# A change to a kernel

A Trainium2 kernel in raw Bass. Each change is traced through the code before it is run; then its result is given, and at the end why.

## The inputs

From the reference program:

~~~python
D_MODEL = 1024
BATCH = 1
SEQ = 1024
DEPTH = 1
GRID_W = 64
CTX_LEN = 256
A_HEAD_DIM = 64
A_HEADS = D_MODEL // A_HEAD_DIM
A_WIDTH = A_HEADS * A_HEAD_DIM
A_DECAY_LORA = 64
A_ICLR_LORA = 64
A_CONV = 3
R_QK_DIM = 256
R_HEADS = D_MODEL // R_QK_DIM
R_V_DIM = 2 * R_QK_DIM
R_QK_WIDTH = R_HEADS * R_QK_DIM
R_V_WIDTH = R_HEADS * R_V_DIM
R_CHUNK = 128
ROPE_BASE = 10000.0
NORM_EPS = 1e-6
A_GN_EPS = 64e-5
R_GN_EPS = 1e-5
L2_EPS = 1e-12
IN_SIZES = (3 * A_WIDTH, A_WIDTH, 2 * A_DECAY_LORA, 2 * A_ICLR_LORA,
            R_QK_WIDTH, R_QK_WIDTH, R_V_WIDTH, R_V_WIDTH, D_MODEL, D_MODEL)
N_IN = sum(IN_SIZES)
_first_inputs = first_inputs
_narrow_inputs = first_inputs
MIX_WIDTH = D_MODEL
ATTN_HEADS = 4
QK_HEAD_DIM = 64
V_HEAD_DIM = 2 * QK_HEAD_DIM
ATTN_WIDTH = ATTN_HEADS * V_HEAD_DIM
QK_WIDTH = ATTN_HEADS * 2 * QK_HEAD_DIM
ROT_DIM = QK_HEAD_DIM // 4
ROPE_THETA = 500000.0
QBLOCK = 128
RNN_WIDTH = MIX_WIDTH - ATTN_WIDTH
RNN_HEADS = 8
RNN_CONV_WIDTH = 4
def setup_inputs(seed=0):
    out = dict(first_inputs(seed))
    for name, value in second_inputs(seed + 1).items():
        if name != "x":
            out[name + "_2"] = value
    return out
def setup_inputs(seed=0):
    import zlib
    import numpy as np
    out = dict(_drawn_inputs(seed))
    spreads = {}
    factors = {}
    for name, (base, spread) in spreads.items():
        noise = np.random.default_rng([zlib.crc32(name.encode()), seed]).standard_normal(out[name].shape)
        drawn = base * np.exp(spread * noise) if base else spread * noise
        out[name] = jnp.asarray(drawn.astype(out[name].dtype))
    for name, factor in factors.items():
        out[name] = (out[name] * factor).astype(out[name].dtype)
    return out
~~~

## The kernel

This version passes the check below. Parts that the changes do not touch are left out, as marked.

~~~python
from contextlib import ExitStack
import numpy as np
import concourse.bass as bass
from concourse import mybir
F32 = mybir.dt.float32
F32R = mybir.dt.float32r
I32 = mybir.dt.int32
ALU = mybir.AluOpType
ACT = mybir.ActivationFunctionType
AX = mybir.AxisListType
P = 128
D = 1024
# ... lines 13 to 37 left out
    def done(self, ins):
        self.n += 1
        ins.then_inc(self.sem, 1)
        return ins
    def wait(self, back=0):
        self.eng.wait_ge(self.sem, self.it * self.per + (self.base + self.n - back))
# ... lines 44 to 51 left out
class Ring:
    def __init__(self, nc, ctx):
        self.nc, self.uses = nc, 0
        sem = lambda n: ctx.enter_context(nc.semaphore(n))
# ... lines 56 to 105 left out
        done = self.hi_part if k != self.order[-1] else self.hi_done
# ... lines 107 to 129 left out
    mm = nc.tensor.matmul(dst, a[0], b[0], start=start, stop=False)
# ... lines 131 to 151 left out
def norm_inputs(nc, G, ring, xT, ada_w, w_first, u, uhl):
    MS, MT, CA, SP, SQ = 16, 24, 2 * HALF, TA // 2, TA // 4
    with ExitStack() as ctx:
        sb = lambda n, s: ctx.enter_context(nc.sbuf_tensor(n, s, F32))
        sem = lambda n: ctx.enter_context(nc.semaphore(n))
# ... lines 157 to 173 left out
        with nc.Block() as block:
# ... lines 175 to 218 left out
            def _(pe):
# ... lines 220 to 229 left out
                def ada(m, bank, groups, w, k):
                    pe.wait_ge(ada_in[m % NA], 16 * (m // NA + 1))
                    for n, g in enumerate(groups):
                        mm = nc.tensor.matmul(ps[32 * g:32 * g + 32, bank, 0:w], cond[:, k], aw[:, m % NA, n * w:(n + 1) * w], start=k == 0, stop=k == KT - 1)
                    mm.then_inc(ada_used, 1)
                def turn(tiles, bank, n):
                    pe.wait_ge(line_out, n)
                    for j in range(tiles):
                        mm = nc.tensor.transpose(ps[:, bank, j * P:(j + 1) * P], lines[n - 1][:, j * P:(j + 1) * P], ident)
# ... lines 239 to 247 left out
            def _(dve):
# ... lines 249 to 261 left out
                def row(m0, tiles, bank, n):
                    m1 = m0 + 4 * tiles
                    dve.wait_ge(turned, n)
                    s.done(nc.vector.tensor_tensor(
                        mod[:, m0:m1, :].rearrange("p (g j) a -> p g j a", g=4),
                        ps[:, bank, 0:tiles * P].rearrange("p (j g c) -> p g j c", j=tiles, g=4)[:, :, :, 0:2],
# ... lines 268 to 290 left out
    at = lambda n: n * TA
# ... lines 292 to 300 left out
def project(nc, G, ring, u, uhl, w_in, w_rv, w_lora, proj, v_tok, X):
# ... lines 302 to 328 left out
    START, at = [], 27
# ... lines 330 to 338 left out
    with ExitStack() as ctx:
        sb = lambda n, s: ctx.enter_context(nc.sbuf_tensor("pr_" + n, s, F32))
        sem = lambda n: ctx.enter_context(nc.semaphore("pr_" + n))
# ... lines 342 to 354 left out
        der, half = sb("der", [P, 4, 16]), sb("half", [P, 1])
# ... lines 356 to 361 left out
        def names(part):
# ... lines 363 to 367 left out
            for d in range(2):
                dve += [f"{e}{d}" for e in ("L", "mid", "c", "cm")]
# ... lines 370 to 378 left out
        with nc.Block() as block:
# ... lines 380 to 464 left out
            def _(pe):
                mmul = nc.tensor.matmul
# ... lines 467 to 488 left out
                def lora(n, y):
                    i, part = UNITS[n]
                    t0, w = PARTS[part]
                    for x in range(2):
                        r = slice(64 * x, 64 * x + 64)
                        mm = mmul(ps[:, 6 + x, 0:w], wl[r, y], lo[r, y, t0:t0 + w], start=True, stop=True)
                        did("pe", mm, n, f"{'wa'[y]}{x}")
                def heads(bank, src, w):
                    return mmul(ps[:, bank, 0:w], K("heads64"), src[:, 0:w], start=True, stop=True)
                def portion(n, p):
# ... lines 499 to 512 left out
                    elif p == 2:
                        was("act", pe, n, "w1")
                        lora(n, 1)
                    elif p == 3:
# ... lines 517 to 519 left out
                    elif p == 8 and part < 2:
                        was("dve", pe, n, "bon")
                        did("pe", heads(7, bon, w), n, "bon")
                for j in range(NJ):
# ... lines 524 to 527 left out
                    elif j >= NB:
# ... lines 529 to 532 left out
            def _(act):
# ... lines 534 to 550 left out
                def portion(n, p):
# ... lines 552 to 561 left out
                    elif p == 1:
# ... lines 563 to 567 left out
                        for x in range(2):
                            was("act", act, n, f"w{x}")
                            did("act", A(mK[x][:, 0:w], mK[x][:, 0:w], ACT.Identity, scale=-W_DECAY / 2, bias=half[:, 0:1]), n, f"lw{x}")
                    elif p == 2:
                        was("dve", act, n, "ck")
                        did("act", A(kk[:, 0:w], k_[:, 0:w], ACT.Square, scale=PC("k_k", i)), n, "sq")
                    elif p == 3:
# ... lines 575 to 577 left out
                    elif p == 4:
# ... lines 579 to 583 left out
                    elif p == 5:
# ... lines 585 to 589 left out
                    elif p == 6 and x_part:
# ... lines 591 to 621 left out
            def _(dve):
# ... lines 623 to 649 left out
                def decay(n, x):
# ... lines 651 to 656 left out
                    did("dve", V.tensor_tensor_scan(c, chunk[:, 0:w], lw, 0.0, ALU.mult, ALU.add), n, f"L{x}")
                    was("dve", dve, n, f"L{x}")
# ... lines 659 to 673 left out
                def queries(n, x):
# ... lines 675 to 679 left out
                    if part < 2:
                        did("dve", V.tensor_tensor(AR[x][:, 0:nt, 1], AR[x][:, 0:nt, 1], by(r_[:, 0:w]), ALU.mult), n, f"R{x}")
                def portion(n, p):
# ... lines 683 to 694 left out
                    elif p == 2 and x_part:
# ... lines 696 to 699 left out
                    elif p in (3, 4):
                        decay(n, p - 3)
                    elif p == 5:
# ... lines 703 to 711 left out
                    elif p == 6:
                        keys(n, 0)
                        queries(n, 1)
                    elif p == 7:
# ... lines 716 to 721 left out
                    elif p == 8 and x_part:
# ... lines 723 to 732 left out
                V.memset(half[:], -W_DECAY / 2).then_inc(der_ready, 1)
# ... lines 734 to 747 left out
class Marks:
    def __init__(self, nc, ctx, name, names):
        self.sem = ctx.enter_context(nc.semaphore(name)) if ctx is not None else nc.alloc_semaphore(name)
        self.names = names
        self.at = {n: k + 1 for k, n in enumerate(names)}
# ... lines 753 to 758 left out
    def done(self, ins, name):
        assert self.names[self.n % len(self.names)] == name, (self.names[self.n % len(self.names)], name)
        self.n += 1
        ins.then_inc(self.sem, 1)
    def wait(self, eng, i, name):
        eng.wait_ge(self.sem, i * len(self.names) + self.at[name])
CST = {n: k for k, n in enumerate(
    ["ident", "ident64", "heads64", "after", "from", "before", "upto", "chunk", "rot", "ahead", "behind", "up", "down",
     "row", "rest"] + [f"lev{m}" for m in range(7)])}
def constants():
    p, f = np.arange(P)[:, None], np.arange(P)[None, :]
    t = {"ident": p == f, "ident64": p % 64 == f % 64, "heads64": p // 64 == f // 64,
         "after": f > p, "from": f >= p, "before": f < p, "upto": f <= p,
# ... lines 772 to 779 left out
NT = TA // P
HP = D // P
# ... lines 782 to 784 left out
def rwkv(nc, G, proj, Xd, oa, v_tok, rope):
    with nc.cleanup_on_exit(), ExitStack() as ctx:
        sb = lambda n, s, d=F32: ctx.enter_context(nc.sbuf_tensor("b_" + n, s, d))
        sem = lambda n: nc.alloc_semaphore("b_" + n)
# ... lines 789 to 794 left out
        Bt = [even["B"], [sb(f"Bt{x}", [P, TA])[:] for x in range(2)]]
        Kt = [even["K"], [sb(f"Kt{x}", [P, TA])[:] for x in range(2)]]
        Vv = [even["V"], sb("V", [P, TA])[:]]
        o = [sb(f"o{b}", [P, T]) for b in range(2)]
        ga, bonv, osq = G["area"](7 * T, T), sb("bonv", [P, T]), sb("osq", [P, T])
        dmp = sb("dmp", [P, HP, 2, NT])
        two_sets = lambda n, shape: [[sb(f"{n}{x}{e}", shape) for e in range(2)] for x in range(2)]
        tri = two_sets("tri", [P, 4, P])
        MB = two_sets("MB", [P, 4, P + 64])
        MrkT = two_sets("MrkT", [P, 4, P])
        AM = two_sets("AM", [P, 4, 2, 64])
        KV = two_sets("KV", [P, 2, 4, 64])
# ... lines 807 to 814 left out
        C0 = [sb(f"C0{x}", [P, 4, P]) for x in range(2)]
        WN = [sb(f"WN{x}", [P, 4, 2, 64]) for x in range(2)]
        Wt, nY = [t[:, :, 0] for t in WN], [t[:, :, 1] for t in WN]
        GT = [sb(f"GT{x}", [P, 2, P]) for x in range(2)]
        QT = [sb(f"QT{x}", [P, 2, 64]) for x in range(2)]
        S = [sb(f"S{x}", [P, 2, 64]) for x in range(2)]
        ps = ctx.enter_context(nc.psum_tensor("b_ps", [P, 8, HALF], F32))
        bank = lambda x, b: ps[:, 4 * x + b]
        heads = lambda x, b: ps[:, 4 * x + b].rearrange("p (q f) -> p q f", q=4)
        by_head = lambda t: t.rearrange("p (t h c) -> p h t c", t=2, h=2)
        spare = lambda h: bank(h, 3)
        both = lambda x: ps[:, 4 * x + 1:4 * x + 3].rearrange("p b (q a f) -> p (b q) a f", q=2, a=2)
        last = LEVELS - 1
        def front_names(n, x):
            xs = n > 0
            return {"pe": ["T1", "T0", "gB", "gK", "XT", "MakV"], "act": ["Ktok", "Vtok", "Atok", "Btok", "AMv"],
                    "dve": ["tri", "MrbT", "MakT", "MrkT"] if xs else ["tri", "MakT"], "pool": ["Mr", "Y0", "AMr"]}
        high_on_dve = lambda x: x == 1
        def level_names(n, x):
            return {"pe": ["F0", "E0"] + sum(([f"F{m}", f"EY{m}"] for m in range(1, 5)), []) + ["F5", "Y5", "Y6"],
                    "act": ["E0"] + sum(([f"low{m}"] + ([] if high_on_dve(x) else [f"high{m}"]) for m in range(1, 5)), []) + ["Y5", "Y6"],
                    "dve": ["G0", "G1"] + sum(([f"G{m}"] + ([f"high{m - 1}"] if high_on_dve(x) and m < LEVELS - 1 else []) for m in range(2, LEVELS)), [])}
        def back_names(n, x):
            xs = n > 0
            return {"pe": ["C0", "MC", "XR", "GQ", "Z0"] + (["O0"] if xs else []) + (["Z1"] if n < 4 else []) + (["O1"] if xs else []),
                    "act": ["C0"] + (["O"] if n in (1, 2) else []),
                    "dve": ["R", "W", "nY"] + (["GT"] if xs else []) + ["QT", "S0"] + (["S1"] if n < 4 else []) + (["O"] if n > 2 else [])}
        def marks(kind, names):
            return [{e: Marks(nc, None, f"b_{e}_{kind}{x}", sum(([f"{n}.{q}" for q in names(n, x)[e]] for n in range(5)), []))
                     for e in ("pe", "act", "dve", "pool") if e in names(0, x)} for x in range(2)]
        F, L, B = marks("front", front_names), marks("level", level_names), marks("back", back_names)
        high = lambda x: L[x]["dve" if high_on_dve(x) else "act"]
        pe_t = Marks(nc, None, "b_pe_tail", ["mu", "var"])
        act_t = Marks(nc, None, "b_act_tail", ["oln", "or"])
        dve_t = Marks(nc, None, "b_dve_tail", ["omu0", "omu", "ovar0", "ovar", "on", "oaff"])
        pool_t = Marks(nc, None, "b_pool_tail", ["osq", "o3", "o4"])
        data_in, fin_in, stored = [G["pre"]["b_in"], sem("data_in1")], sem("fin_in"), sem("stored")
        q_in = [sem(f"q_in{b}") for b in range(2)]
        rot_step, pre = sem("rot_step"), G["pre"]
        set_up, s_zero = sem("set_up"), [sem("s_zero_fwd"), sem("s_zero_bwd")]
        UNITS_B = [(i, n) for i in range(HP) for n in range(5)]
        before = lambda i, n: (i, n - 1) if n else (i - 1, 4)
        after = lambda i, n: ((i, n + 1) if n < 4 else (i + 1, 0)) if (i, n) != UNITS_B[-1] else None
        par_of = lambda i, n: (5 * i + n) % 2
        at = lambda x, n: PAIRS[x][n]
        slot = lambda i, n: (4 * i + n - 1) % 2
        q_count = lambda i, n: 16 * 2 * ((4 * i + n - 1) // 2 + 1)
        keys_a = lambda i, n, x, t: AR[slot(i, n)][x][:, t, 0] if n else AC[i % 2][x][:, t]
        with nc.Block() as block:
            @block.sync
            def _(sp):
                def load(i):
                    b = i % 2
                    if i >= 2:
                        for x in range(2):
                            B[x]["dve"].wait(sp, i - 2, "4.QT")
# ... lines 871 to 876 left out
                def load_q(i, n):
                    c = 4 * i + n - 1
                    if c >= 2:
                        for x in range(2):
                            B[x]["dve"].wait(sp, (c - 2) // 4, f"{(c - 2) % 4 + 1}.GT")
# ... lines 882 to 900 left out
                for i in range(HP):
                    if i == HP - 1:
                        for x in range(2):
                            B[x]["dve"].wait(sp, HP - 2, "4.QT")
# ... lines 905 to 917 left out
            def _(pool):
                tt, ts = nc.gpsimd.tensor_tensor, nc.gpsimd.tensor_scalar
                def front(i, n):
# ... lines 921 to 924 left out
                    for x in range(2):
                        i_, n_ = before(i, n)
                        if i_ >= 0:
                            B[x]["pe"].wait(pool, i_, f"{n_}.XR")
# ... lines 929 to 945 left out
                def turn(piece):
                    op, a, half = piece // 4, piece % 4 // 2, piece % 2
                    c = slice(half * HALF, (half + 1) * HALF)
                    for y in range(2):
# ... lines 950 to 956 left out
                        elif op == 1:
# ... lines 958 to 965 left out
                for i, n in UNITS_B:
# ... lines 967 to 973 left out
                    if after(i, n):
                        front(*after(i, n))
            @block.scalar
            def _(act):
# ... lines 978 to 983 left out
                def keys_out(i, n, x):
                    e = par_of(i, n)
                    F[x]["pe"].wait(act, i, f"{n}.T1")
                    for c in range(2):
                        F[x]["act"].done(A(KV[x][e][:, c].rearrange("p (h t) c -> p h t c", h=2), by_head(bank(x, 1)[:, 256 * c:256 * c + 256]), ACT.Copy), f"{n}.{'KV'[c]}tok")
                def pairs_out(i, n, x):
                    e = par_of(i, n)
                    F[x]["pe"].wait(act, i, f"{n}.T0")
                    F[x]["act"].done(A(AM[x][e][:, :, 0].rearrange("p (h t) c -> p h t c", h=2), by_head(bank(x, 0)[:, 0:256]), ACT.Copy), f"{n}.Atok")
                    F[x]["act"].done(A(MB[x][e][:, :, P:P + 64].rearrange("p (h t) c -> p h t c", h=2), by_head(bank(x, 0)[:, 256:512]), ACT.Copy), f"{n}.Btok")
                def start_out(i, n, x):
                    e = par_of(i, n)
                    F[x]["pe"].wait(act, i, f"{n}.MakV")
                    F[x]["act"].done(A(AM[x][e][:, :, 1], bank(x, 0)[:, 0:256].rearrange("p (q c) -> p q c", q=4), ACT.Copy), f"{n}.AMv")
                def e_first(i, n, x):
                    L[x]["pe"].wait(act, i, f"{n}.E0")
                    L[x]["act"].done(A(E[x], heads(x, 1), ACT.Copy), f"{n}.E0")
                def ey_out(i, n, x, m):
                    L[x]["pe"].wait(act, i, f"{n}.EY{m}")
                    L[x]["act"].done(A(EY[x][:, 0:2], both(x)[:, 0:2], ACT.Copy), f"{n}.low{m}")
                    if not high_on_dve(x):
                        L[x]["act"].done(A(EY[x][:, 2:4], both(x)[:, 2:4], ACT.Copy), f"{n}.high{m}")
                def y_out(i, n, x, m):
                    L[x]["pe"].wait(act, i, f"{n}.Y{m}")
                    L[x]["act"].done(A(Y[x], heads(x, 2), ACT.Copy), f"{n}.Y{m}")
                def solved(i, n, x):
                    B[x]["pe"].wait(act, i, f"{n}.C0")
                    B[x]["act"].done(A(C0[x][:], heads(x, 3), ACT.Copy), f"{n}.C0")
                def out(i, n, x):
                    B[x]["pe"].wait(act, i, f"{n}.O1")
                    if i >= 2:
                        act.wait_ge(stored, 16 * (i - 1))
                    B[x]["act"].done(A(o[i % 2][:, at(x, n) * P:(at(x, n) + 2) * P], bank(x, 3)[:, 0:256], ACT.Copy), f"{n}.O")
                for x in range(2):
                    keys_out(0, 0, x)
                    pairs_out(0, 0, x)
                for x in range(2):
                    start_out(0, 0, x)
                for x in range(2):
                    e_first(0, 0, x)
                for i, n in UNITS_B:
                    nxt = after(i, n)
                    for m in range(1, 5):
                        for x in range(2):
                            ey_out(i, n, x, m)
                    for x in range(2):
                        y_out(i, n, x, 5)
                    if nxt:
                        for x in range(2):
                            keys_out(*nxt, x)
                    for x in range(2):
                        y_out(i, n, x, last)
                    for x in range(2):
# ... lines 1037 to 1054 left out
            def _(pe):
                mmul = nc.tensor.matmul
                tp = nc.tensor.transpose
                def over_heads(i, src, name):
                    for h in range(2):
                        mm = mmul(spare(h), K("heads64"), src[:, h * HALF:(h + 1) * HALF], start=True, stop=True)
                    pe_t.done(mm, name)
                def mean(i):
                    for x in range(2):
                        B[x]["dve"].wait(pe, i, "4.O")
# ... lines 1065 to 1068 left out
                def turn_kv(i, n, x):
                    cols = lambda t: slice((at(x, n) + t) * P, (at(x, n) + t + 1) * P)
                    i_, n_ = before(i, n)
# ... lines 1072 to 1075 left out
                    if i_ >= 0:
                        L[x]["act"].wait(pe, i_, f"{n_}.low4")
                    for t in range(2):
                        tp(bank(x, 1)[:, t * P:(t + 1) * P], Kt[i % 2][x][:, cols(t)], K("ident"))
                    for t in range(2):
                        mm = tp(bank(x, 1)[:, (2 + t) * P:(3 + t) * P], Vv[i % 2][:, cols(t)], K("ident"))
                    F[x]["pe"].done(mm, f"{n}.T1")
                def turn_ab(i, n, x):
                    cols = lambda t: slice((at(x, n) + t) * P, (at(x, n) + t + 1) * P)
                    i_, n_ = before(i, n)
                    if i_ >= 0:
                        L[x]["dve"].wait(pe, i_, f"{n_}.G{last}")
                    for t in range(2):
                        tp(bank(x, 0)[:, t * P:(t + 1) * P], keys_a(i, n, x, t), K("ident"))
                    for t in range(2):
                        mm = tp(bank(x, 0)[:, (2 + t) * P:(3 + t) * P], Bt[i % 2][x][:, cols(t)], K("ident"))
                    F[x]["pe"].done(mm, f"{n}.T0")
                def gram(i, n, x, src):
                    w = 2 * P if n else P
                    for t in range(2):
                        for h in range(2):
                            q, r = 2 * h + t, slice(64 * h, 64 * h + 64)
                            mm = mmul(bank(x, q // 2)[:, (q % 2) * 256:(q % 2) * 256 + w],
# ... lines 1099 to 1107 left out
                def start(i, n, x):
# ... lines 1109 to 1111 left out
                    for q in range(4):
                        mm = mmul(bank(x, 1)[:, q * P:(q + 1) * P], Mr[x][:, q], ident_r[:], start=True, stop=True)
                    F[x]["pe"].done(mm, f"{n}.XT")
                    for q in range(4):
                        mm = mmul(bank(x, 0)[:, q * 64:(q + 1) * 64], MakT[x][:, q], KV[x][e][:, 1, q], start=True, stop=True)
                    F[x]["pe"].done(mm, f"{n}.MakV")
                def quad(bk, lhsT, rhs):
                    for q in range(4):
                        mm = mmul(bk[:, q * P:(q + 1) * P], lhsT[:, q], rhs[:, q], start=True, stop=True)
                    return mm
                def f(i, n, x, m):
                    L[x]["dve"].wait(pe, i, f"{n}.G{m}")
                    if m == 0:
                        F[x]["act"].wait(pe, i, f"{n}.AMv")
                    elif m == 1:
                        L[x]["act"].wait(pe, i, f"{n}.E0")
                    else:
                        L[x]["act"].wait(pe, i, f"{n}.low{m - 1}")
                    for q in range(4):
                        if q == 2 and m > 1:
                            high(x).wait(pe, i, f"{n}.high{m - 1}")
                        mm = mmul(bank(x, 0)[:, q * P:(q + 1) * P], E[x][:, q] if m else Mr[x][:, q], Gs[x][m % 2][:, q], start=True, stop=True)
                    L[x]["pe"].done(mm, f"{n}.F{m}")
                def e_first(i, n, x):
                    L[x]["dve"].wait(pe, i, f"{n}.G0")
                    L[x]["pe"].done(quad(bank(x, 1), Gs[x][0], Mr[x]), f"{n}.E0")
                def ey(i, n, x, m):
                    i_, n_ = before(i, n)
                    if m == 1:
                        F[x]["pool"].wait(pe, i, f"{n}.Y0")
                        if i_ >= 0:
                            B[x]["dve"].wait(pe, i_, f"{n_}.S1" if n_ < 4 else f"{n_}.S0")
                    for q in range(4):
                        mm = mmul(both(x)[:, q], Gs[x][m % 2][:, q], EY[x][:, q], start=True, stop=True)
                    L[x]["pe"].done(mm, f"{n}.EY{m}")
                def y_next(i, n, x, m):
                    L[x]["dve"].wait(pe, i, f"{n}.G{m}")
                    if m == 6:
                        L[x]["act"].wait(pe, i, f"{n}.Y5")
                    L[x]["pe"].done(quad(bank(x, 2), Gs[x][m % 2], Y[x]), f"{n}.Y{m}")
                def levels(i, n):
                    for m in range(1, 6):
                        for x in range(2):
                            f(i, n, x, m)
                            if m < 5:
                                ey(i, n, x, m)
                            else:
                                y_next(i, n, x, m)
                        if m == 1 and i and n == 0:
                            mean(i - 1)
                        if m == 1 and i and n == 1:
                            for x in range(2):
                                B[x]["dve"].wait(pe, i, "0.QT")
                            variance(i - 1)
                def solve(i, n, x):
                    i_, n_ = before(i, n)
                    L[x]["act"].wait(pe, i, f"{n}.Y{last}")
                    F[x]["pool"].wait(pe, i, f"{n}.AMr")
                    if i_ >= 0:
                        if n_ == 0:
                            B[x]["dve"].wait(pe, i_, "0.QT")
                        else:
                            B[x]["act" if n_ <= 2 else "dve"].wait(pe, i_, f"{n_}.O")
                    if n < 2 and i:
                        dve_t.wait(pe, i - 1, "omu" if n == 0 else "ovar")
                    B[x]["pe"].done(quad(bank(x, 3), Y[x], Rr[x]), f"{n}.C0")
                def product(i, n, x):
                    B[x]["act"].wait(pe, i, f"{n}.C0")
                    B[x]["pe"].done(quad(bank(x, 3), tri[x][par_of(i, n)], C0[x]), f"{n}.MC")
                def refine(i, n, x):
                    B[x]["dve"].wait(pe, i, f"{n}.R")
                    B[x]["pe"].done(quad(bank(x, 3), Y[x], Gs[x][1]), f"{n}.XR")
                def passing(i, n, x):
                    e = par_of(i, n)
                    f0 = 0 if n else P
                    B[x]["dve"].wait(pe, i, f"{n}.nY")
                    for t in range(2):
                        for h in range(2):
                            q = 2 * h + t
                            mm = mmul(bank(x, 3)[64 * h:64 * h + 64, t * 192 + f0:(t + 1) * 192], Wt[x][:, q], MB[x][e][:, q, f0:192], start=True, stop=True)
                    B[x]["pe"].done(mm, f"{n}.GQ")
# ... lines 1193 to 1211 stand in the diff
                    for h in range(2):
                        mmul(o_of(n, x, k, h), KV[x][e][:, 1, 2 * h + t], MrkT[x][e][:, 2 * h + t], start=True, stop=False)
                    for h in range(2):
                        mmul(o_of(n, x, k, h), nY[x][:, 2 * h + t], MB[x][e][:, 2 * h + t, 0:P], start=False, stop=False)
# ... lines 1216 to 1236 stand in the diff
                for step in (turn_kv, turn_ab, gram_b, gram_k, start):
                    for x in range(2):
                        step(0, 0, x)
                for x in range(2):
                    f(0, 0, x, 0)
                    e_first(0, 0, x)
                for i, n in UNITS_B:
                    nxt = after(i, n)
                    levels(i, n)
                    if nxt:
                        turn_kv(*nxt, 0)
                        turn_kv(*nxt, 1)
                    for x in range(2):
                        y_next(i, n, x, last)
                        if nxt:
                            turn_ab(*nxt, x)
                    solve(i, n, 0)
                    solve(i, n, 1)
                    if nxt:
                        gram_b(*nxt, 0)
                        gram_b(*nxt, 1)
                    product(i, n, 0)
                    product(i, n, 1)
                    if nxt:
                        gram_k(*nxt, 0)
                        gram_k(*nxt, 1)
                    refine(i, n, 0)
                    refine(i, n, 1)
                    if nxt:
                        start(*nxt, 0)
                        start(*nxt, 1)
                        for x in range(2):
                            f(*nxt, x, 0)
# ... lines 1270 to 1277 stand in the diff
            def _(dve):
                V = nc.vector
                dm = G["dm"]
                V.tensor_copy(ident_r[:], K("ident")).then_inc(set_up, 1)
                for x in range(2):
                    V.tensor_copy(tri[x][0][:], rep(K("ident"), 4)).then_inc(set_up, 1)
                    V.tensor_copy(tri[x][1][:], rep(K("ident"), 4)).then_inc(set_up, 1)
                V.tensor_tensor(dmp[:, :, 0, NT - 1:NT], dm[:, :, 0, NT - 1:NT], dm[:, :, 0, 0:1], ALU.mult).then_inc(set_up, 1)
                V.tensor_tensor(dmp[:, :, 0, 0:NT - 1], dm[:, :, 0, 0:NT - 1], dm[:, :, 0, 1:NT], ALU.mult).then_inc(set_up, 1)
                V.tensor_tensor(dmp[:, :, 1, 1:NT], dm[:, :, 1, 1:NT], dm[:, :, 1, 0:NT - 1], ALU.mult).then_inc(set_up, 1)
                dve.wait_ge(set_up, 8)
                def center(i):
                    pe_t.wait(dve, i, "mu")
                    for h, name in enumerate(("omu0", "omu")):
                        t = o[i % 2][:, h * HALF:(h + 1) * HALF]
                        dve_t.done(V.scalar_tensor_tensor(t, spare(h), -1.0 / 64, t, ALU.mult, ALU.add), name)
                def spread(i):
                    pe_t.wait(dve, i, "var")
                    for h, name in enumerate(("ovar0", "ovar")):
                        dve_t.done(V.tensor_scalar(osq[:, h * HALF:(h + 1) * HALF], spare(h), 1.0 / 64, 64e-5, ALU.mult, ALU.add), name)
# ... lines 1298 to 1308 left out
                strict = [K("after"), K("before")]
                incl = [K("from"), K("upto")]
                def masks_b(i, n, x):
# ... lines 1312 to 1314 left out
                    if n:
                        F[x]["dve"].done(V.tensor_tensor(MB[x][e][:, :, 0:P], two(x, 1), rep(incl[x], 4), ALU.mult), f"{n}.MrbT")
# ... lines 1317 to 1322 left out
                def join(i, n, x, m):
                    if m == 0:
                        F[x]["pe"].wait(dve, i, f"{n}.XT")
                    else:
                        L[x]["pe"].wait(dve, i, f"{n}.F{m - 1}")
                    L[x]["dve"].done(V.tensor_tensor(Gs[x][m % 2][:], heads(x, 0 if m else 1), rep(K(f"lev{m}"), 4), ALU.mult), f"{n}.G{m}")
                def high_out(i, n, x, m):
                    L[x]["pe"].wait(dve, i, f"{n}.EY{m}")
                    L[x]["dve"].done(V.tensor_copy(EY[x][:, 2:4], both(x)[:, 2:4]), f"{n}.high{m}")
                def residual(i, n, x):
                    B[x]["pe"].wait(dve, i, f"{n}.MC")
                    B[x]["dve"].done(V.tensor_tensor(Gs[x][1][:], AM[x][par_of(i, n)][:].rearrange("p q a c -> p q (a c)"), heads(x, 3), ALU.subtract), f"{n}.R")
                def refined(i, n, x):
                    B[x]["pe"].wait(dve, i, f"{n}.XR")
                    B[x]["dve"].done(V.tensor_tensor(Wt[x], C0[x][:, :, 0:64], heads(x, 3)[:, :, 0:64], ALU.add), f"{n}.W")
                    B[x]["dve"].done(V.scalar_tensor_tensor(nY[x], heads(x, 3)[:, :, 64:P], -1.0, C0[x][:, :, 64:P], ALU.mult, ALU.subtract), f"{n}.nY")
                def passed(i, n, x):
                    B[x]["pe"].wait(dve, i, f"{n}.GQ")
                    two_ = bank(x, 3)[:, 0:384].rearrange("p (t f) -> p t f", t=2)
                    if n:
                        B[x]["dve"].done(V.tensor_tensor(GT[x][:], AR[slot(i, n)][x][:, :, 1], two_[:, :, 0:P], ALU.subtract), f"{n}.GT")
                    B[x]["dve"].done(V.tensor_tensor(QT[x][:], K("ident64").rearrange("p (t f) -> p t f", t=2), two_[:, :, P:192], ALU.subtract), f"{n}.QT")
# ... lines 1345 to 1352 stand in the diff
                    t = o[i % 2][:, at(x, n) * P:(at(x, n) + 2) * P]
                    B[x]["dve"].done(V.tensor_tensor(t, t, bank(x, 3)[:, 0:256], ALU.add), f"{n}.O")
                def zero(i, x):
                    if i:
                        B[x]["pe"].wait(dve, i - 1, "4.O1")
                    V.memset(S[x][:, 0], 0.0).then_inc(s_zero[x], 1)
                for step in (masks_b, masks_k):
                    for x in range(2):
                        step(0, 0, x)
                for m in range(2):
                    for x in range(2):
                        join(0, 0, x, m)
                for i, n in UNITS_B:
                    nxt = after(i, n)
                    if n == 0:
                        for x in range(2):
                            zero(i, x)
                    for m in range(1, LEVELS):
                        if m > 1:
                            for x in range(2):
                                join(i, n, x, m)
                            for x in range(2):
                                if high_on_dve(x) and m < LEVELS - 1:
                                    high_out(i, n, x, m - 1)
                    if i and n in tail:
                        for step in tail[n]:
                            step(i - 1)
                    if nxt:
                        for x in range(2):
                            masks_b(*nxt, x)
                    for x in range(2):
                        residual(i, n, x)
                    if nxt:
                        for x in range(2):
                            masks_k(*nxt, x)
                    for x in range(2):
                        refined(i, n, x)
                    if nxt:
                        for m in range(2):
                            for x in range(2):
                                join(*nxt, x, m)
                    for x in range(2):
                        passed(i, n, x)
                    for k in range(1 if n == 4 else 2):
                        for x in range(2):
                            state(i, n, x, k)
                    if n > 2:
                        for x in range(2):
                            out(i, n, x)
                def finish(i):
                    t = o[i % 2][:]
                    act_t.wait(dve, i, "or")
                    dve_t.done(V.scalar_tensor_tensor(t, t, PC("a_ln_w", i), osq[:], ALU.mult, ALU.mult), "on")
                    dve.wait_ge(fin_in, 32 * i + 32)
                    dve_t.wait(dve, i, "on")
                    dve_t.done(V.scalar_tensor_tensor(t, t, PC("a_ln_b", i), bonv[:], ALU.add, ALU.add), "oaff")
                    dve_t.wait(dve, i, "oaff")
                    pool_t.done(V.tensor_tensor(t[:, 0:HALF], t[:, 0:HALF], ga[:, 0:HALF], ALU.mult), "o3")
                    pool_t.done(V.tensor_tensor(t[:, HALF:], t[:, HALF:], ga[:, HALF:], ALU.mult), "o4")
                for step in (center, spread, finish):
                    step(HP - 1)
R_HEADS = 4
def head0(G):
    area = G["area"]
    return {"k": area(0, 2, TA), "cs": area(2 * TA, 2, 2, T), "v": area(2 * TA + 4 * T, HALF)}
def load_head0(nc, sp, G, proj, v_tok, rope):
    t, pre = head0(G), G["pre"]
    sp.dma_start(t["k"], proj[R_K:R_K + 2].rearrange("a p t -> p a t")).then_inc(pre["k_in"], 16)
    sp.dma_start(t["v"], v_tok[0, 9 * P:10 * P]).then_inc(pre["v9_in"], 16)
# ... lines 1422 to 1426 left out
def rope_2d():
    half = 64
    freqs = np.float32(10000.0) ** (-np.arange(half, dtype=np.float32) / np.float32(half))
# ... lines 1430 to 1435 left out
def retention(nc, G, ring, proj, v_tok, rope, oa, orr, w_next):
    NH = R_HEADS
    BWD = [9, 8, 7, 6, 5, 4, 3, 2, 1]
    with nc.cleanup_on_exit(), ExitStack() as ctx:
        sb = lambda n, s: ctx.enter_context(nc.sbuf_tensor("c_" + n, s, F32))
        sem = lambda n: nc.alloc_semaphore("c_" + n)
# ... lines 1442 to 1477 left out
        at = lambda i, t: 8 * i + t + 1
        cols = lambda t: slice(t * P, (t + 1) * P)
        with nc.Block() as block:
# ... lines 1481 to 1598 left out
            def _(pe):
                mmul = nc.tensor.matmul
# ... lines 1601 to 1612 left out
                def zb(i, t):
# ... lines 1614 to 1618 left out
                    elif i:
# ... lines 1620 to 1623 left out
                    for a in range(2):
                        mm = mmul(ps[:, 2 * (j % 2) + a], KB[:, t, a * P:(a + 1) * P], v[t], start=True, stop=True)
                    mm.then_inc(zb_done, 1)
                def o_late(i, t):
# ... lines 1628 to 1632 left out
                    elif t <= 5:
                        pe.wait_ge(ob_out, ob_at(i, t + 2))
                    for a in range(2):
                        mm = mmul(ps[:, 4 + t % 2], QB[:, a, cols(t)], SB[:, (t + 1) % 2, a], start=a == 0, stop=a == 1)
                    mm.then_inc(ob_done, 1)
                def zf(i, t):
                    if t == 8:
                        pe.wait_ge(sb_done, zb_at(i, 2))
                    elif t == 9:
# ... lines 1642 to 1645 left out
                    for a in range(2):
                        mm = mmul(ps[:, b + a], KF[:, t, a * P:(a + 1) * P], v[t], start=True, stop=True)
                    mm.then_inc(zf_done, 1)
                def scores(i, t):
# ... lines 1650 to 1657 left out
                    for a in range(2):
                        mm = mmul(ps[:, 2 + t % 2, 0:P], k[i % 2][:, a, cols(t)], q[i % 2][:, a, cols(t)], start=a == 0, stop=a == 1)
                    mm.then_inc(s_done, 1)
                def o(i, t):
# ... lines 1662 to 1669 left out
                    mmul(dst, sm[:, t % 2], v[t], start=True, stop=False)
                    pe.wait_ge(sf_done, zf_at(i, t - 1 if t else 9))
                    for a in range(2):
                        mm = mmul(dst, QF[:, a, cols(t)], SF[:, t % 2, a], start=False, stop=a == 1)
# ... lines 1674 to 1682 left out
                for i in range(NH):
                    for t in BWD:
# ... lines 1685 to 1695 left out
                        elif t <= 7:
# ... lines 1697 to 1708 left out
            def _(dve):
# ... lines 1710 to 1722 left out
                def rotate(x, sw, x_in, sw_in, step, ready, i, n):
                    t = x[i % 2][:, :, 0:T]
                    if n == 0:
                        dve.wait_ge(sw_in[i % 2], 32 * (i // 2 + 1))
                        V.tensor_tensor(sw[:], sw[:], cs[:, 1], ALU.mult).then_inc(step, 1)
                    elif n == 1:
                        dve.wait_ge(x_in[i % 2], 16 * (i // 2 + 1))
                        V.tensor_tensor(t, t, cs[:, 0], ALU.mult).then_inc(step, 1)
                    else:
                        dve.wait_ge(step, 2 * i)
# ... lines 1733 to 1841 left out
    def wait(self, eng, tiles):
        eng.wait_ge(self.lo_ready, self.base + tiles)
# ... lines 1844 to 1847 left out
def rope_partial():
# ... lines 1849 to 1853 left out
    for b in range(2):
        for half in range(2):
            r = slice(64 * b + 8 * half, 64 * b + 8 * half + 8)
            out[r, 0], out[r, 1] = np.cos(ang), np.sin(ang) * (2 * half - 1)
# ... lines 1858 to 1861 left out
def mix(nc, G, ring, oa, orr, w_a, w_r, w_o, gates, xT, w2, w_v2, a1, qk, v, xg, x2, rope, table, mask, mask_dram):
# ... lines 1863 to 1865 left out
    with ExitStack() as ctx:
        sem = lambda n: ctx.enter_context(nc.semaphore(f"mx_{n}"))
# ... lines 1868 to 1903 left out
        with nc.Block() as block:
# ... lines 1905 to 1953 left out
            def _(act):
# ... lines 1955 to 1998 left out
                for j in range(4, 33):
# ... lines 2000 to 2007 left out
                    elif 9 <= j < 25:
# ... lines 2009 to 2119 left out
            def _(dve):
# ... lines 2121 to 2151 left out
                for p in range(RP):
                    dst = merged if p < 2 else other
                    for m in range(KT):
                        for h in range(2):
# ... lines 2156 to 2164 left out
                            elif p < MP:
# ... lines 2166 to 2226 left out
def attend(nc, G, ring, qk, v, mask, w_a, w_x, xr, gr, cat, w_next):
    LAM0 = 0.8 - 0.6
    with nc.cleanup_on_exit(), ExitStack() as ctx:
        sem = lambda m: nc.alloc_semaphore(f"at_{m}")
# ... lines 2231 to 2258 left out
        S = ps[:, 0:4].rearrange("p (c b) f -> p c (b f)", c=2)
# ... lines 2260 to 2262 left out
        with nc.Block() as block:
# ... lines 2264 to 2281 left out
            def _(pe):
# ... lines 2283 to 2285 left out
                def sc(n):
# ... lines 2287 to 2292 left out
                    for b in range(0, w, HALF):
                        for c in range(2):
                            r = slice(64 * c, 64 * c + 64)
                            nc.tensor.matmul(S[:, c, b:min(w, b + HALF)], qk[r, h, t * P:(t + 1) * P],
                                             qk[r, 4 + h, b:min(w, b + HALF)], start=True, stop=b + HALF < w)
                    for c in range(2):
                        nc.tensor.matmul(S[:, c, t * P:w], id_r[:], mask_r[:], start=False, stop=True).then_inc(scores, 1)
# ... lines 2300 to 2317 left out
                def gates(k, x):
# ... lines 2319 to 2328 left out
                    for half in range(2):
                        mm = nc.tensor.matmul(ps[:, 1 + 2 * half], wg[:, x, k], xc[k % 2][:, half * HALF:(half + 1) * HALF], start=True, stop=True)
# ... lines 2331 to 2357 left out
            def _(act):
# ... lines 2359 to 2366 left out
                def exp(n, c):
# ... lines 2368 to 2371 left out
                    A(p[:, n % 2, c, 0:w], S[:, c, 0:w], ACT.Exp, scale=-1.0, bias=nb[:, n % 2, c:c + 1],
# ... lines 2373 to 2462 left out
            def _(dve):
# ... lines 2464 to 2489 left out
                def peak(n, c):
# ... lines 2491 to 2494 left out
                    V.tensor_reduce(nb[:, n % 2, c:c + 1], S[:, c, 0:w], AX.X, ALU.min).then_inc(nb_ready, 1)
# ... lines 2496 to 2585 left out
def out_up(nc, G, ring, cat, w_o, x2, w_up, w_down, xb, ff, out):
# ... lines 2587 to 2590 left out
    with ExitStack() as ctx:
        sem = lambda n: ctx.enter_context(nc.semaphore(f"ou_{n}"))
# ... lines 2593 to 2604 left out
        up_made, up_taken, padded, step, convolved, gelu, done = (
            sem(m) for m in ("up_made", "up_taken", "padded", "step", "convolved", "gelu", "done"))
# ... lines 2607 to 2619 left out
        with nc.Block() as block:
# ... lines 2621 to 2729 left out
            def _(pe):
# ... lines 2731 to 2736 left out
                def spread_out(src):
                    for h in range(2):
                        half = slice(64 * h, 64 * h + 64)
                        mm = nc.tensor.matmul(ps[:, 6 + h], ident[half, 64 * h:64 * h + 1].to_broadcast([64, P]), src[half], start=True, stop=True)
# ... lines 2741 to 2786 left out
                for l in range(FT):
                    hi, lo = ring.split_ready(pe, 0, 0, 2 * RP + l)
                    for m in range(2):
# ... lines 2790 to 2795 left out
                        for c in range(2):
# ... lines 2797 to 2805 left out
                            elif n == 0:
# ... lines 2807 to 2838 left out
            def _(dve):
# ... lines 2840 to 2851 left out
                for p in range(RP):
                    for m in range(KT):
# ... lines 2854 to 2872 left out
                        elif m:
# ... lines 2874 to 2878 left out
                s = Steps(dve, step)
# ... lines 2880 to 2993 left out
    at = np.cumsum([0, 3 * D, D, 128, 128, D, D, RV, RV, D, D])
# ... lines 2995 to 3047 left out
~~~

## The check

Each version is built for the chip and then run in the instruction-level simulator with its race detector on. The run must end, and the outputs must be finite and agree with the reference within bounds. A version can fail by a data race, a semaphore race, a deadlock, NaN or inf, wrong values, a read of memory that it has not written, or a refusal by the build. The simulator fills memory that was never written with NaN and refuses most reads of bytes that still belong to an earlier tile.

## Change 1, to the kernel above

~~~diff
--- before.py
+++ after.py
@@ -1193,19 +1193,17 @@
                 half = lambda h: slice(64 * h, 64 * h + 64)
                 tile = lambda n, x, k: TILES[x][2 * n + k] - at(x, n)
                 passes = lambda n, k: not (n == 4 and k == 1)
-                z_of = lambda n, x, k, h: bank(x, 2)[half(h), tile(n, x, k) * 64:tile(n, x, k) * 64 + 64]
+                z_of = lambda x, k, h: bank(x, 2 - k)[half(h), 0:64]
                 o_of = lambda n, x, k, h: bank(x, 3)[half(h), tile(n, x, k) * P:(tile(n, x, k) + 1) * P]
                 def state_local(i, n, x, k):
                     e, t = par_of(i, n), tile(n, x, k)
-                    if k == 0:
-                        if n:
-                            B[x]["dve"].wait(pe, i, f"{n - 1}.S1")
-                    else:
-                        B[x]["dve"].wait(pe, i, f"{n}.S0")
+                    if k:
+                        i_, n_ = after(i, n)
+                        L[x]["act"].wait(pe, i_, f"{n_}.E0")
                     for h in range(2):
-                        mmul(z_of(n, x, k, h), KV[x][e][:, 0, 2 * h + t], KV[x][e][:, 1, 2 * h + t], start=True, stop=False)
+                        mmul(z_of(x, k, h), KV[x][e][:, 0, 2 * h + t], KV[x][e][:, 1, 2 * h + t], start=True, stop=False)
                     for h in range(2):
-                        mmul(z_of(n, x, k, h), MB[x][e][:, 2 * h + t, P:P + 64], nY[x][:, 2 * h + t], start=False, stop=False)
+                        mmul(z_of(x, k, h), MB[x][e][:, 2 * h + t, P:P + 64], nY[x][:, 2 * h + t], start=False, stop=False)
                 def out_local(i, n, x, k):
                     e, t = par_of(i, n), tile(n, x, k)
                     B[x]["dve"].wait(pe, i, f"{n}.QT")
@@ -1216,21 +1214,26 @@
                 def state_carried(i, n, x, k):
                     s = (2 * n + k) % 2
                     B[x]["dve"].wait(pe, i, f"{n}.QT")
-                    if k == 0 and n == 0:
+                    if k:
+                        B[x]["dve"].wait(pe, i, f"{n}.S0")
+                    elif n:
+                        B[x]["dve"].wait(pe, i, f"{n - 1}.S1")
+                    else:
                         pe.wait_ge(s_zero[x], i + 1)
                     for h in range(2):
-                        mm = mmul(z_of(n, x, k, h), QT[x][half(h), tile(n, x, k)], S[x][half(h), s], start=False, stop=True)
+                        mm = mmul(z_of(x, k, h), QT[x][half(h), tile(n, x, k)], S[x][half(h), s], start=False, stop=True)
                     B[x]["pe"].done(mm, f"{n}.Z{k}")
                 def out_carried(i, n, x, k):
                     s = (2 * n + k) % 2
-                    if not passes(n, k):
+                    if k:
                         B[x]["dve"].wait(pe, i, f"{n}.S0")
                     for h in range(2):
                         mm = mmul(o_of(n, x, k, h), S[x][half(h), s], GT[x][half(h), tile(n, x, k)], start=False, stop=True)
                     B[x]["pe"].done(mm, f"{n}.O{k}")
-                def states(i, n, k):
-                    for step, needed in ((state_local, passes(n, k)), (out_local, n), (state_carried, passes(n, k)), (out_carried, n)):
-                        if needed:
+                def states(i, n):
+                    for step, k in ((state_local, 0), (out_local, 0), (state_local, 1), (state_carried, 0), (out_carried, 0),
+                                    (out_local, 1), (state_carried, 1), (out_carried, 1)):
+                        if n if step in (out_local, out_carried) else passes(n, k):
                             for x in range(2):
                                 step(i, n, x, k)
                 pe.wait_ge(set_up, 8)
@@ -1270,8 +1273,7 @@
                             e_first(*nxt, x)
                     passing(i, n, 0)
                     passing(i, n, 1)
-                    for k in range(2):
-                        states(i, n, k)
+                    states(i, n)
                 mean(HP - 1)
                 variance(HP - 1)
             @block.vector
@@ -1345,8 +1347,7 @@
                 def state(i, n, x, k):
                     c = TILES[x][2 * n + k]
                     B[x]["pe"].wait(dve, i, f"{n}.Z{k}")
-                    t = c - at(x, n)
-                    B[x]["dve"].done(V.tensor_scalar(S[x][:, 1 - k], bank(x, 2)[:, t * 64:(t + 1) * 64], dmp[:, i, x, c:c + 1], None, ALU.mult), f"{n}.S{k}")
+                    B[x]["dve"].done(V.tensor_scalar(S[x][:, 1 - k], bank(x, 2 - k)[:, 0:64], dmp[:, i, x, c:c + 1], None, ALU.mult), f"{n}.S{k}")
                 def out(i, n, x):
                     B[1 - x]["act"].wait(dve, i, f"{5 - n}.O")
                     B[x]["pe"].wait(dve, i, f"{n}.O1")
~~~

### Trace

1. Hunks in order.
- `z_of` moves from `bank(x, 2)` at column `tile*64` to `bank(x, 2 - k)` at columns 0:64. Step k=0 stays in bank 2 and k=1 goes to bank 1 of side x.
- `state_local` drops its waits on `S1` of unit n-1 and on `S0`. For k=1 it gains `L[x]["act"].wait(pe, i_, f"{n_}.E0")` for the next unit.
- `state_carried` receives the `S0` and `S1` waits.
- `out_carried` waits on `S0` for every k=1.
- `states` fixes a new order for both k at once, and its caller loses the k loop.
- DVE `state` reads `bank(x, 2 - k)[:, 0:64]`.

2. Does the order of `done` calls still fit the marks? `back_names` for pe is C0, MC, XR, GQ, Z0, O0, Z1, O1 for n=1..3. The new order per x gives Z0 (state_carried 0), O0, Z1, O1. At n=0 the out steps are skipped, which leaves Z0, Z1. At n=4, `passes(4, 1)` is false, which leaves Z0, O0, O1. The lists give the same names, so the assert holds, and the counts per unit are unchanged.

3. Can `after(i, n)` be None in `state_local`? The k=1 call runs only for n<4, where it returns (i, n+1). The name `{n+1}.E0` stands in `level_names` under act. Unit (7,4) has only k=0. No bad unpacking arises.

4. Bank 2, step k=0, without its old wait. Which earlier accesses of bank 2 remain? Of the previous unit, DVE `S0` reads bank 2. Before it can be overwritten, `ey(i, n, x, 1)` waits on `S1` of the previous unit, or on `S0` when that unit has n=4; both cover `S0`. Within the unit, EY1 to EY4, Y5 and Y6 write bank 2, and ACT's `y_out` for Y6 reads it; `solve` waits on `L act Y6` before C0 is issued. DVE `high_out` for x=1 ends with `high4`, which `f(i, n, x, 5)` waits for. The printed calls for the next unit (turns, XT, MakV, F0, E0, and `gram` at `bank(x, q // 2)` with q up to 3) use banks 0 and 1. Bank 2 is therefore free when z0 starts, and the dropped wait was not needed for it.

5. Bank 1, step k=1. What touches bank 1 just before? For the next unit, XT writes it and `join(nxt, 0)` reads it as G0; PE `e_first` waits on G0, writes E0, and ACT copies `heads(x, 1)` and marks `E0`. The new wait is on exactly that mark, so the copy is complete before z1 writes. Gram readers and the earlier K/V copies come before XT, whose own waits (lines 1109 to 1111) are left out but unaltered. The next writer of bank 1 is `ey(nxt, x, 1)`, through `both(x)`, banks 1 and 2. It waits on `S1` of the unit before, and DVE `S1` is the read of bank 1. That closes both ends.

6. Is anything between z1 and EY1 in bank 1? After `states`, `levels(nxt)` runs `f(.., 1)` in bank 0, then `ey`. `mean` and `variance` use `spare(h)`, bank 3. Nothing lies between.

7. Accumulation bits. The Trainium skill's PSUM page says a `first_mm` clears the bits of a whole 2 KiB bank in the written quadrants, so two open groups that both use `first_mm` must not share one. z0 stays open from step 1 to step 4 of `states`, in bank 2; z1 opens meanwhile in bank 1. The halves h=0 and h=1 occupy partitions 0-63 and 64-127, separate quadrants. For `o_of`, both k share bank 3 at different columns: `out_local 0` opens, `out_carried 0` closes, and only then `out_local 1` opens. Clearing bits leaves the finished columns' data, so k=0 results stand. Opening `out_local 1` earlier would have broken them; it does not happen.

8. Bank collisions. While DVE `S0` reads bank 2, PE may run `out_carried 0` and `out_local 1` in bank 3; `state_carried 1` in bank 1 waits for `S0`. While `S1` reads bank 1, PE runs `out_carried 1` in bank 3 and F1 in bank 0. `out_local 0` in bank 3 waits on `QT`, after DVE's GQ read. No shared bank appears.

9. The S slots. s = (2n+k)%2 = k. Z0 reads S[0]; `S0` writes S[1]; Z1 reads S[1]; `S1` writes S[0]. Z0 waits `S1` of n-1, or `s_zero` at n=0. Is O0, also a reader of S[0], complete before `S1` overwrites it? O0 precedes Z1 in PE order, and `S1` waits on Z1; the TensorE page states that matmuls complete in program order. The previous unit's O1, a reader of S[1], precedes Z0, which `S0` waits for. At n=4, O1 waits `S0`. `zero` waits `4.O1`. All orders hold.

10. Other operands: z locals read KV, MB and nY. `passing` waited on nY, and nY is rewritten only after XR of the next unit, later in PE order. The KV and MB sets alternate by parity, so `keys_out(nxt)` writes the other set. Shapes are [64 partitions, 64 columns] on both sides, and DVE reads [128, 64].

11. Does the new E0 wait make a cycle? PE has issued `e_first(nxt)` before `passing`. E0 needs G0, which DVE issues in `join(nxt, 0)` before `passed`. ACT then needs to reach its E0 copy without needing anything after z1. The danger is ACT `out` at n=1 or 2, which waits on O1: if ACT issued it before `e_first(nxt)`, PE and ACT would block each other. ACT lines 1037 to 1054 are left out.

12. What do printed lines bound there? O1 needs QT, DVE issues `passed` after `join(nxt, 1)`, that join needs F0, and F0 at m=0 waits `AMv`. So in the passing code ACT must place `start_out(nxt)` before `out`. The prologue places `e_first` right after `start_out`, and PE likewise issues E0 before `passing`. An `out` between the two is possible but nothing printed indicates it. The tail steps of ACT concern unit i-1, and DVE's matching steps in `tail[n]` precede `residual`, so they give no printed cycle.

13. Weighing. The riskiest new access is z1 in bank 1; it is closed before by the wait on `{n_}.E0` and after by `ey`'s wait on `S1`. Bits, marks and S slots close. The remaining doubt is a deadlock through the unseen ACT order of `out` against `e_first`. The forecast is a pass.

Verdict before the run: it passes the check (chance of passing: 87 in 100).

### Result

The version passed the check. It also gave the right result on a Trainium2 chip.

## Why change 1 passed

A near version read memory that it had not written, or went out of bounds:

~~~text
RuntimeError: Attempt to read data for sbuf tensor b_S0 (id: 92) accessed memory that's potentially conflicting with
  - pr_lo (line 340, 
~~~

From that version to this one (the hunks that bear on the fault; 9 others are left out):

~~~diff
--- before.py
+++ after.py
@@ -1211,9 +1215,10 @@
                     s = (2 * n + k) % 2
                     B[x]["dve"].wait(pe, i, f"{n}.QT")
-                    if k == 0:
-                        if n:
-                            B[x]["dve"].wait(pe, i, f"{n - 1}.S1")
-                        else:
-                            pe.wait_ge(s_zero[x], i + 1)
+                    if k:
+                        B[x]["dve"].wait(pe, i, f"{n}.S0")
+                    elif n:
+                        B[x]["dve"].wait(pe, i, f"{n - 1}.S1")
+                    else:
+                        pe.wait_ge(s_zero[x], i + 1)
                     for h in range(2):
                         mm = mmul(z_of(x, k, h), QT[x][half(h), tile(n, x, k)], S[x][half(h), s], start=False, stop=True)
@@ -1227,9 +1232,9 @@
                     B[x]["pe"].done(mm, f"{n}.O{k}")
                 def states(i, n):
-                    for step, ks in ((state_local, (0, 1)), (out_local, (0, 1)), (state_carried, (0,)), (out_carried, (0, 1)), (state_carried, (1,))):
-                        for k in ks:
-                            if n if step in (out_local, out_carried) else passes(n, k):
-                                for x in range(2):
-                                    step(i, n, x, k)
+                    for step, k in ((state_local, 0), (out_local, 0), (state_local, 1), (state_carried, 0), (out_carried, 0),
+                                    (out_local, 1), (state_carried, 1), (out_carried, 1)):
+                        if n if step in (out_local, out_carried) else passes(n, k):
+                            for x in range(2):
+                                step(i, n, x, k)
                 pe.wait_ge(set_up, 8)
                 for step in (turn_kv, turn_ab, gram_b, gram_k, start):
~~~

The easiest place to break was the carried matmul of k=1. It reads `S[x][half(h), s]` with s = 1, a half that only DVE's `S0` writes; `s_zero` covers half 0 alone, through `V.memset(S[x][:, 0], 0.0)`. The change removes the `S0` wait from `state_local`, and `state_carried` takes it over: `if k: B[x]["dve"].wait(pe, i, f"{n}.S0")`.

The near version's `state_carried` had no `S0` wait for k=1. It relied on `out_carried` running earlier in its order, but `out_carried` is skipped at n = 0. There PE could read half 1 of S before anything had written it. The message names `b_S0`, side 0's S, in memory conflicting with `pr_lo`, which fits: at i = 0 and n = 0 nothing has written half 1 of S before `S0`.

The other risk is z1 in bank 1. It holds because `L[x]["act"].wait(pe, i_, f"{n_}.E0")` puts z1 after ACT's copy from that bank, and the next `ey` at m = 1 waits for `S1`, whose instruction reads z1. Bank 3 takes one open group at a time: `out_local` of k=1 follows `out_carried` of k=0. The PSUM page's rule on two open groups makes that order matter. The same version gave the right result on a chip.

The trace in hindsight. Steps 5 and 9 carried the forecast: z1 is fenced by `E0` and `S1`, and the two halves of S alternate. The near version's trap, half 1 of S at n = 0, is closed only in passing: step 1 records that `state_carried` "receives the `S0` and `S1` waits" and step 8 says "`state_carried 1` in bank 1 waits for `S0`". No step asks who writes S[1] before Z1 when the out steps are skipped; step 9 names write and read without their wait.

Steps 11 and 12 rested on ACT lines left out. The result settles that doubt: no deadlock arose from `out` against `e_first`.

To carry over. When a wait moves between steps that a condition can skip, check at the first unit that each reader still waits for its own writer, and not through a step that is skipped there.
